# A change to a kernel

A Trainium2 kernel in Tile for eight cores. Each change is traced through the code before it is run; then its result is given, and at the end why.

## The inputs

From the reference program:

~~~python
D_MODEL = 1024
BATCH = 1
SEQ = 512
DEPTH = 1
HGRN_HEADS = 4
HGRN_HEAD_DIM = 128
HGRN_WIDTH = HGRN_HEADS * HGRN_HEAD_DIM
HGRN_CHUNK = 64
FOX_HEADS = 8
FOX_HEAD_DIM = 64
FOX_WIDTH = FOX_HEADS * FOX_HEAD_DIM
FOX_QBLOCK = 128
PEER_HEADS = 8
PEER_DK = 256
PEER_DK_HALF = PEER_DK // 2
N_KEYS = 128
N_EXPERTS = N_KEYS * N_KEYS
PEER_TOPK = 16
PEER_CHUNK = 128
RMS_EPS = 1e-6
_IN_SIZES = (HGRN_WIDTH, HGRN_WIDTH, HGRN_WIDTH, HGRN_WIDTH,
             FOX_WIDTH, FOX_WIDTH, FOX_WIDTH, FOX_HEADS,
             D_MODEL, D_MODEL)
IN_WIDTH = sum(_IN_SIZES)
IN_SPLITS = tuple(int(v) for v in np.cumsum(_IN_SIZES)[:-1])
kernel_name = "hgrn2_fox_gated_peer_block"
_drawn_inputs = setup_float32
def setup_float32(seed: int = 0) -> dict:
    key = jax.random.key(0)
    ks = jax.random.split(key, 16)
    f32 = jnp.float32
    nrm = lambda k, shape, s: jax.random.normal(k, shape, f32) * s
    return {
        "x": nrm(ks[0], (BATCH, SEQ, D_MODEL), 1.0),
        "norm_mix_w": 1.0 + nrm(ks[1], (DEPTH, D_MODEL), 0.02),
        "w_in": nrm(ks[2], (DEPTH, D_MODEL, IN_WIDTH), D_MODEL ** -0.5),
        "hgrn_lb_logits": nrm(ks[3], (DEPTH + 1, HGRN_WIDTH), 0.5),
        "hgrn_norm_w": 1.0 + nrm(ks[4], (DEPTH, HGRN_WIDTH), 0.02),
        "fox_f_bias": 2.0 + nrm(ks[5], (DEPTH, FOX_HEADS), 0.5),
        "w_branch_hgrn": nrm(ks[6], (DEPTH, HGRN_WIDTH, D_MODEL), HGRN_WIDTH ** -0.5),
        "w_branch_fox": nrm(ks[7], (DEPTH, FOX_WIDTH, D_MODEL), FOX_WIDTH ** -0.5),
        "w_out": nrm(ks[8], (DEPTH, D_MODEL, D_MODEL), D_MODEL ** -0.5),
        "norm_ffn_w": 1.0 + nrm(ks[9], (DEPTH, D_MODEL), 0.02),
        "peer_w_q": nrm(ks[10], (DEPTH, D_MODEL, PEER_HEADS * PEER_DK), D_MODEL ** -0.5),
        "peer_sub_keys": nrm(ks[11], (DEPTH, PEER_HEADS, 2, N_KEYS, PEER_DK_HALF), PEER_DK_HALF ** -0.5),
        "peer_u": nrm(ks[12], (DEPTH, N_EXPERTS, D_MODEL), D_MODEL ** -0.5),
        "peer_v": nrm(ks[13], (DEPTH, N_EXPERTS, D_MODEL), 0.5),
        "norm_final_w": 1.0 + nrm(ks[14], (D_MODEL,), 0.02),
    }
def setup_float32(seed=0):
    import zlib
    import numpy as np
    out = dict(_drawn_inputs(seed))
    spreads = {}
    factors = {'hgrn_norm_w': 3.012, 'norm_final_w': 2.874}
    for name, (base, spread) in spreads.items():
        noise = np.random.default_rng([zlib.crc32(name.encode()), seed]).standard_normal(out[name].shape)
        drawn = base * np.exp(spread * noise) if base else spread * noise
        out[name] = __import__('jax').numpy.asarray(drawn.astype(out[name].dtype))
    for name, factor in factors.items():
        out[name] = (out[name] * factor).astype(out[name].dtype)
    return out
def setup_inputs():
    return {k: jnp.asarray(v).astype(jnp.bfloat16) for k, v in setup_float32(0).items()}
~~~

## The kernel

This version passes the check below.

~~~python
import concourse.bass as bass
from concourse import mybir
from concourse.kernels.custom_comms.mesh import (
    tile_mesh_allgather_device,
    tile_mesh_alltoall_device,
    tile_mesh_einops_device,
    tile_mesh_reducescatter_device,
)
BF = mybir.dt.bfloat16
F32 = mybir.dt.float32
U32 = mybir.dt.uint32
A = mybir.AluOpType
AF = mybir.ActivationFunctionType
AX = mybir.AxisListType
RG = [list(range(8))]
ALL = ("core_a", "core_b", "hbm")
NQ = 4
def input_shard_spec():
    return {
        "hgrn_lb_logits": (None, ("core_a", "core_b")),
        "hgrn_norm_w": (None, ALL),
        "fox_f_bias": (None, ALL),
        "peer_w_q": (None, None, ALL),
        "peer_sub_keys": (None, ALL, None, None, None),
        "peer_u": (None, ALL, None),
        "peer_v": (None, ALL, None),
    }
def kernel(tc, ins, outs):
    nc = tc.nc
    V, S, G, PE, SP = nc.vector, nc.scalar, nc.gpsimd, nc.tensor, nc.sync
    pid = SP.partition_id()
    x = ins["x"]
    def after_dep(inst, before):
        tc.add_manual_dep(inst.ins, before.ins.name, mybir.DependencyInfo(mybir.DependencyClass.Sync, mybir.DependencyReason.DATA))
    w_in = ins["w_in"]
    with (
        tc.sbuf_pool(name="keep", bufs=1) as keep,
        tc.psum_pool(name="ps", bufs=1) as ps,
    ):
        def bank(dt=F32, tag="mx"):
            n = 512 if dt == F32 else 1024
            return ps.tile([128, n], dt, tag=tag, name=tag, bufs={"mx": 4, "ut": 2, "v": 2}[tag])
        ident = keep.tile([128, 128], BF, name="ident")
        G.memset(ident[:], 1.0)
        G.affine_select(ident[:], ident[:], pattern=[[-1, 128]], compare_op=A.is_equal, fill=0.0, base=0, channel_multiplier=1)
        epst = keep.tile([128, 1], F32, name="epst")
        V.memset(epst[:], 1e-6)
        mhalf = keep.tile([128, 4], F32, name="mhalf")
        V.memset(mhalf[:], -0.5)
        warm = keep.tile([128, 1], F32, name="warm")
        S.activation(warm[:], epst[:], AF.Silu)
        man = tc.manual_schedule(engines={V.engine})
        man.__enter__()
        peer_cm = tc.sbuf_pool(name="mixp", bufs=1)
        mp = peer_cm.__enter__()
        xt = [mp.tile([128, 1024], BF, name=f"x{i}", tag=f"x{i}") for i in range(4)]
        wn8 = mp.tile([8, 128], BF, name="wn8")
        for i in range(4):
            (SP if i % 2 == 0 else S).dma_start(out=xt[i][:], in_=x[0, 128 * i:128 * i + 128, :])
            if i == 1:
                S.dma_start(out=wn8[:], in_=ins["norm_mix_w"][0].rearrange("(k p) -> k p", k=8))
        wst = mp.tile([128, 8, 712], BF, name="wst")
        wv = mp.tile([128, 8, 192], BF, name="wv")
        def wcols(off, n):
            return w_in[0, :, bass.ds(off, n)].rearrange("(k p) c -> p k c", p=128)
        head = (pid // 2) * 128
        par = (pid % 2) * 64
        SP.dma_start(out=wst[:, :, 0:64], in_=wcols(pid * 64 + 2048, 64))
        SP.dma_start(out=wst[:, :, 64:128], in_=wcols(pid * 64 + 1536, 64))
        SP.dma_start(out=wst[:, :, 128:256], in_=wcols(head, 128))
        SP.dma_start(out=wst[:, :, 256:384], in_=wcols(head + 512, 128))
        SP.dma_start(out=wst[:, :, 384:448], in_=wcols(pid * 64 + 2560, 64))
        SP.dma_start(out=wst[:, :, 448:449], in_=wcols(pid + 3584, 1))
        SP.dma_start(out=wv[:, :, 0:64], in_=wcols(head + 1088 - par, 64))
        SP.dma_start(out=wv[:, :, 64:128], in_=wcols(pid * 64 + 1024, 64))
        SP.dma_start(out=wv[:, :, 128:192], in_=wcols(pid * 64 + 3072, 64))
        SP.dma_start(out=wst[:, :, 456:584], in_=wcols(pid * 128 + 3592, 128))
        SP.dma_start(out=wst[:, :, 584:712], in_=wcols(pid * 128 + 4616, 128))
        lbt = mp.tile([128, 2], BF, name="lbt")
        S.dma_start(out=lbt[:], in_=ins["hgrn_lb_logits"].rearrange("a c -> c a"))
        nwt = mp.tile([128, 1], BF, name="nwt")
        S.dma_start(out=nwt[64:128, :], in_=ins["hgrn_norm_w"].rearrange("a c -> c a"))
        fbt = mp.tile([128, 1], BF, name="fbt")
        S.dma_start(out=fbt[64:65, :], in_=ins["fox_f_bias"][:, :])
        wq = keep.tile([128, 8, 256], BF, name="wq")
        SP.dma_start(out=wq[:], in_=ins["peer_w_q"][0].rearrange("(k p) n -> p k n", p=128))
        keys = keep.tile([128, 2, 128], BF, name="keys")
        SP.dma_start(out=keys[:], in_=ins["peer_sub_keys"][0, 0].rearrange("a n d -> n a d"))
        ut = keep.tile([128, 8, 2048], BF, name="ut")
        us = []
        def load_u(es):
            for e in es:
                u = keep.tile([128, 1024], BF, tag="us", name="us", bufs=8)
                SP.dma_start(out=u[:], in_=ins["peer_u"][0, 128 * e:128 * e + 128, :])
                us.append(u)
        load_u(range(8))
        wab = mp.tile([128, 8, 1024], BF, name="wab")
        SP.dma_start(out=wab[0:64], in_=ins["w_branch_fox"][0].rearrange("(s p) n -> p s n", p=64))
        SP.dma_start(out=wab[64:128], in_=ins["w_branch_hgrn"][0].rearrange("(s p) n -> p s n", p=64))
        wout = mp.tile([128, 8, 1024], BF, name="wout")
        SP.dma_start(out=wout[:], in_=ins["w_out"][0].rearrange("(k p) n -> p k n", p=128))
        xown = mp.tile([64, 1024], BF, name="xown")
        for q in range(NQ):
            SP.dma_start(out=xown[q::4, :], in_=x[0, bass.ds(pid * 64 + 16 * q, 16), :])
        wfb = mp.tile([64, 1024], BF, name="wfb")
        SP.dma_start(out=wfb[:], in_=ins["norm_ffn_w"][0:1, :].partition_broadcast(64))
        load_u(range(8, 16))
        xT = mp.tile([128, 8, 512], BF, name="xT")
        ssq = mp.tile([128, 4], F32, name="ssq")
        rst = mp.tile([128, 4], F32, name="rst")
        junk = mp.tile([128, 1024], BF, name="junk")
        identf = mp.tile([128, 128], F32, name="identf")
        ones = mp.tile([128, 512], BF, name="ones")
        V.memset(ones[:], 1.0)
        fmask = mp.tile([128, 128], BF, name="fmask")
        V.memset(fmask[:], 0.0)
        hmask = mp.tile([128, 32], F32, name="hmask")
        V.memset(hmask[:], 1.0)
        vblk = mp.tile([128, 4, 4, 128], BF, name="vblk")
        V.memset(vblk[:], 0.0)
        V.tensor_copy(identf[:], ident[:])
        onef = mp.tile([128, 128], F32, name="onef")
        V.memset(onef[:], 1.0)
        pwn = bank(BF, "ut")
        PE.transpose(pwn[:, 0:8], wn8[:], ident[0:8, 0:8])
        wcol = mp.tile([128, 8], BF, name="wcol")
        V.tensor_copy(wcol[:], pwn[:, 0:8])
        pts = []
        for i in range(4):
            S.activation(junk[:], xt[i][:], AF.Square, accum_out=ssq[:, i:i + 1])
            pt = bank(BF)
            for k in range(8):
                PE.transpose(pt[:, 128 * k:128 * k + 128], xt[i][:, 128 * k:128 * k + 128], ident[:])
            V.tensor_tensor(xT[:, :, 128 * i:128 * i + 128], pt[:].rearrange("p (k t) -> p k t", k=8), wcol[:].unsqueeze(2).to_broadcast([128, 8, 128]), op=A.mult)
        prb = bank(F32, "ut")
        dg = mp.tile([128, 4, 128], F32, name="dg", tag="thf")
        V.tensor_scalar(rst[:], ssq[:], 1.0 / 1024, 1e-6, op0=A.mult, op1=A.add)
        G.tensor_tensor(rst[:], rst[:], mhalf[:], op=A.pow)
        for i in range(4):
            V.tensor_scalar(dg[:, i, :], identf[:], rst[:, i:i + 1], None, op0=A.mult)
            PE.matmul(prb[:, 128 * i:128 * i + 128], lhsT=onef[:], rhs=dg[:, i, :], start=True, stop=True)
        rbc = mp.tile([128, 512], F32, name="rbc")
        S.copy(rbc[:], prb[:])
        for j in range(4):
            G.affine_select(hmask[32 * j:32 * j + 32, :], hmask[32 * j:32 * j + 32, :], pattern=[[1, 32]], compare_op=A.is_ge, fill=0.0, base=0, channel_multiplier=-1)
        G.affine_select(fmask[:], fmask[:], pattern=[[-1, 128]], compare_op=A.is_ge, fill=-1e30, base=0, channel_multiplier=1)
        stb = mp.tile([128, 4, 128], BF, name="stb")
        G.memset(stb[:], 0.0)
        def proj(lo, n):
            p = bank()
            for k in range(8):
                PE.matmul(p[0:n, :], lhsT=wst[:, k, lo:lo + n], rhs=xT[:, k, :], start=(k == 0), stop=(k == 7))
            return p
        lb = mp.tile([128, 4], F32, name="lb")
        V.tensor_tensor(lb[:, 0:1], lbt[:, 0:1], lbt[:, 1:2], op=A.subtract)
        S.activation(lb[:, 1:2], lb[:, 0:1], AF.Tanh, scale=0.5)
        V.tensor_scalar(lb[:, 2:3], lb[:, 1:2], 0.25, 0.75, op0=A.mult, op1=A.add)
        V.tensor_scalar(lb[:, 3:4], lb[:, 1:2], -0.25, 0.25, op0=A.mult, op1=A.add)
        lbA, lbB = lb[:, 2:3], lb[:, 3:4]
        nlbB = mp.tile([128, 1], F32, name="nlbB")
        V.tensor_scalar(nlbB[:], lbB, -1.0, None, op0=A.mult)
        man.__exit__(None, None, None)
        def rs(out, p, lo=0, hi=128, **kw):
            return V.tensor_tensor(out, p[lo:hi, :], rbc[lo:hi, :], op=A.mult)
        pqg = proj(0, 128)
        fq = mp.tile([64, 512], BF, name="fq")
        V.scalar_tensor_tensor(fq[:], pqg[0:64, :], 0.125, rbc[0:64, :], op0=A.mult, op1=A.mult)
        sgz = mp.tile([128, 512], F32, name="sgz", tag="sc", bufs=2)
        rs(sgz[64:128, :], pqg, 64, 128)
        sg = mp.tile([128, 512], BF, name="sg")
        S.activation(sg[64:128, :].rearrange("p (s t q) -> p s q t", s=8, q=4), sgz[64:128, :].rearrange("p (s q t) -> p s q t", s=8, q=4), AF.Silu)
        pq = proj(128, 128)
        sqz = mp.tile([128, 512], F32, name="sqz", tag="sc", bufs=2)
        rs(sqz[:], pq)
        sq = mp.tile([128, 512], BF, name="sq")
        S.activation(sq[:], sqz[:], AF.Silu)
        pf = proj(256, 128)
        thf = mp.tile([128, 512], F32, name="thf", tag="thf")
        rs(thf[:], pf)
        last_silu = S.activation(thf[:], thf[:], AF.Tanh, scale=0.5)
        kk = mp.tile([128, 512], BF, name="kk")
        V.tensor_scalar(kk[:], thf[:], nlbB[:], lbB, op0=A.mult, op1=A.add)
        pk = proj(384, 65)
        fk = mp.tile([64, 512], BF, name="fk")
        rs(fk[:], pk, 0, 64)
        zf = mp.tile([128, 4, 512], F32, name="zf")
        rs(zf[64:65, 0, :], pk, 64, 65)
        V.tensor_scalar(zf[64:65, 0, :], zf[64:65, 0, :], fbt[64:65, :], None, op0=A.add)
        vh = mp.tile([128, 4, 128], BF, name="vh")
        vf = mp.tile([128, 4, 64], BF, name="vf")
        for i2 in range(2):
            pv = bank()
            for i in (2 * i2, 2 * i2 + 1):
                o = 192 * (i % 2)
                for k in range(8):
                    PE.matmul(pv[:, o:o + 192], lhsT=xT[:, k, 128 * i:128 * i + 128], rhs=wv[:, k, :], start=(k == 0), stop=(k == 7))
            for i in (2 * i2, 2 * i2 + 1):
                o = 192 * (i % 2)
                S.mul(vh[:, i, :], pv[:, o:o + 128], rst[:, i:i + 1])
                V.tensor_scalar(vf[:, i, :], pv[:, o + 128:o + 192], rst[:, i:i + 1], None, op0=A.mult)
        for j in range(4):
            G.tensor_copy(vblk[32 * j:32 * j + 32, :, j, :], vh[32 * j:32 * j + 32, :, :])
        gab = mp.tile([128, 8, 2, 64], BF, name="gab")
        for g in range(2):
            pg = proj(456 + 128 * g, 128)
            V.tensor_tensor(gab[:, :, g, :].rearrange("p s (t q) -> p s q t", q=4), pg[:].rearrange("p (s q t) -> p s q t", s=8, q=4), rbc[:].rearrange("p (s q t) -> p s q t", s=8, q=4), op=A.mult)
        gr = mp.tile([128, 8, 2, 64], BF, name="gr")
        tile_mesh_alltoall_device(tc, gr[:].rearrange("p s g t -> p s (g t)"), gab[:].rearrange("p s g t -> p s (g t)"), replica_groups=RG)
        lf = mp.tile([128, 512], F32, name="lf", tag="x0")
        i0 = S.activation(lf[:], thf[:], AF.Ln, bias=lbA, scale=lbB)
        L = mp.tile([128, 16, 32], F32, name="L", tag="x1")
        V.tensor_tensor_scan(L[:].rearrange("p c t -> p (c t)"), ones[:], lf[:], 0.0, op0=A.mult, op1=A.add)
        Lr = mp.tile([128, 16, 32], F32, name="Lr", tag="x2")
        V.tensor_tensor(Lr[:], L[:], L[:, :, 15:16].to_broadcast([128, 16, 32]), op=A.subtract)
        Lr2 = Lr[:].rearrange("p c t -> p (c t)")
        eq = mp.tile([128, 512], BF, name="eq")
        S.activation(eq[:], Lr2, AF.Exp)
        ek = mp.tile([128, 512], BF, name="ek")
        S.activation(ek[:], Lr2, AF.Exp, scale=-1.0)
        qd = mp.tile([128, 512], BF, name="qd")
        V.tensor_tensor(qd[:], sq[:], eq[:], op=A.mult)
        kd = mp.tile([128, 512], BF, name="kd")
        V.tensor_tensor(kd[:], kk[:], ek[:], op=A.mult)
        Fc = mp.tile([128, 15], F32, name="Fc")
        V.tensor_tensor(Fc[:].unsqueeze(2), L[:, 1:16, 15:16], L[:, 0:15, 15:16], op=A.subtract)
        S.activation(Fc[:], Fc[:], AF.Exp)
        ptk = bank(BF)
        for i in range(4):
            PE.transpose(ptk[:, 128 * i:128 * i + 128], kd[:, 128 * i:128 * i + 128], ident[:])
        kdn = mp.tile([128, 512], BF, name="kdn")
        V.tensor_copy(kdn[:], ptk[:, 0:512])
        psc = bank()
        for i in range(4):
            PE.matmul(psc[:, 128 * i:128 * i + 128], lhsT=kd[:, 128 * i:128 * i + 128], rhs=qd[:, 128 * i:128 * i + 128], start=True, stop=True)
        psc3 = psc[:].rearrange("p (i t) -> p i t", i=4)
        for j in range(4):
            r = slice(32 * j, 32 * j + 32)
            V.tensor_tensor(stb[r, :, 32 * j:32 * j + 32], psc3[r, :, 32 * j:32 * j + 32], hmask[r, :].unsqueeze(1).to_broadcast([32, 4, 32]), op=A.mult)
        Q = [None] * 16
        R = [None] * 16
        for i in range(4):
            pkv = bank()
            PE.matmul(pkv[:], lhsT=kdn[:, 128 * i:128 * i + 128], rhs=vblk[:, i].rearrange("p j v -> p (j v)"), start=True, stop=True)
            for j in range(4):
                c = 4 * i + j
                if c == 15:
                    break
                Q[c] = mp.tile([128, 128], F32, tag="Q", name="Q", bufs=3)
                if c == 0:
                    V.tensor_copy(Q[c][:], pkv[:, 0:128])
                else:
                    V.scalar_tensor_tensor(Q[c][:], Q[c - 1][:], Fc[:, c - 1:c], pkv[:, 128 * j:128 * j + 128], op0=A.mult, op1=A.add)
                R[c + 1] = mp.tile([128, 128], BF, tag="R", name="R", bufs=15)
                S.mul(R[c + 1][:], Q[c][:], Fc[:, c:c + 1])
        po = bank()
        for i in range(4):
            PE.matmul(po[:, 128 * i:128 * i + 128], lhsT=vh[:, i, :], rhs=stb[:, i, :], start=True, stop=False)
            for j in range(4):
                c = 4 * i + j
                if c:
                    PE.matmul(po[:, 32 * c:32 * c + 32], lhsT=R[c][:], rhs=qd[:, 32 * c:32 * c + 32], start=False, stop=(j == 3))
        osq = mp.tile([128, 512], BF, name="osq")
        S.activation(osq[:], po[:], AF.Square)
        pss = bank()
        PE.matmul(pss[:], lhsT=ones[:, 0:128], rhs=osq[:], start=True, stop=True)
        orr = mp.tile([128, 512], F32, name="orr")
        S.activation(orr[64:128], pss[64:128, :], AF.Ln, bias=epst[64:128, :], scale=1.0 / 128)
        S.activation(orr[64:128], orr[64:128], AF.Exp, scale=-0.5)
        ab = mp.tile([128, 8, 64], BF, name="ab")
        ab4 = ab[:].rearrange("p s (t q) -> p s q t", q=4)
        def perm(ap):
            return ap.rearrange("p (s q t) -> p s q t", s=8, q=4)
        ot = mp.tile([128, 512], F32, name="ot")
        V.tensor_tensor(ot[64:128].rearrange("p (s t q) -> p s q t", s=8, q=4), perm(po[64:128, :]), perm(orr[64:128]), op=A.mult)
        V.scalar_tensor_tensor(ab[64:128].rearrange("p s t -> p (s t)"), ot[64:128], nwt[64:128, :], sg[64:128, :], op0=A.mult, op1=A.mult)
        z = zf[64:65]
        V.tensor_scalar(z[:, 1, :], z[:, 0, :], -1.0, None, op0=A.mult)
        V.tensor_tensor(z[:, 1, :], z[:, 0, :], z[:, 1, :], op=A.max)
        i1 = S.activation(z[:, 1, :], z[:, 1, :], AF.Exp, scale=-1.0)
        after_dep(i1, last_silu)
        S.activation(z[:, 1, :], z[:, 1, :], AF.Ln, bias=1.0)
        V.scalar_tensor_tensor(z[:, 2, :], z[:, 0, :], 0.0, z[:, 1, :], op0=A.min, op1=A.subtract)
        V.tensor_tensor_scan(z[:, 3, :], ones[64:65, :], z[:, 2, :], 0.0, op0=A.mult, op1=A.add)
        pcb = bank(F32, "v")
        PE.matmul(pcb[:], lhsT=onef[64:65, :], rhs=z[:, 3, :], start=True, stop=True)
        cb = mp.tile([128, 512], F32, name="cb", tag="x3")
        S.copy(cb[:], pcb[:])
        mxs = mp.tile([128, 12], F32, name="mxs")
        PT = mp.tile([128, 4, 4, 128], BF, name="PT")
        for i in range(4):
            n = 128 * (i + 1)
            pS = bank(F32, "v")
            PE.matmul(pS[:, 0:n], lhsT=fq[:, 128 * i:n], rhs=fk[:, 0:n], start=True, stop=False)
            PE.matmul(pS[:, n - 128:n], lhsT=ident[:], rhs=fmask[:], start=False, stop=True)
            sc = mp.tile([128, 512], F32, tag="sc", name="sc", bufs=2)
            V.tensor_tensor(sc[:, 0:n], pS[:, 0:n], cb[:, 0:n], op=A.subtract)
            V.tensor_reduce(mxs[:, i:i + 1], sc[:, 0:n], axis=AX.X, op=A.max, negate=True)
            P = mp.tile([128, 512], BF, tag="P", name="P", bufs=2)
            S.activation(P[:, 0:n], sc[:, 0:n], AF.Exp, bias=mxs[:, i:i + 1], accum_out=mxs[:, 4 + i:5 + i])
            V.reciprocal(mxs[:, 8 + i:9 + i], mxs[:, 4 + i:5 + i])
            V.tensor_scalar(P[:, 0:n], P[:, 0:n], mxs[:, 8 + i:9 + i], None, op0=A.mult)
            ptp = bank(BF, "v")
            for j in range(i + 1):
                PE.transpose(ptp[:, 128 * j:128 * j + 128], P[:, 128 * j:128 * j + 128], ident[:])
            V.tensor_copy(PT[:, 0:i + 1, i, :], ptp[:, 0:n].rearrange("p (j t) -> p j t", t=128))
        pob = bank(F32, "v")
        for j in range(4):
            PE.matmul(pob[0:64, 128 * j:512], lhsT=vf[:, j, :], rhs=PT[:, j, j:4, :].rearrange("p i t -> p (i t)"), start=(j == 0), stop=(j == 3))
        S.copy(ab4[0:64], perm(pob[0:64, :]))
        rab = mp.tile([128, 8, 64], BF, name="rab")
        tile_mesh_alltoall_device(tc, rab[:], ab[:], replica_groups=RG)
        pa, pb = bank(), bank()
        for k in range(8):
            for s in range(8):
                PE.matmul(pa[:, 64 * k:64 * k + 64], lhsT=wab[64:128, s, 128 * k:128 * k + 128], rhs=rab[64:128, s, :], start=(s == 0), stop=(s == 7))
            for s in range(8):
                PE.matmul(pb[:, 64 * k:64 * k + 64], lhsT=wab[0:64, s, 128 * k:128 * k + 128], rhs=rab[0:64, s, :], start=(s == 0), stop=(s == 7))
        S.activation(gr[:], gr[:], AF.Tanh, scale=0.5)
        m1 = mp.tile([128, 8, 64], BF, name="m1")
        m2 = mp.tile([128, 8, 64], BF, name="m2")
        for hh in range(2):
            ks = slice(4 * hh, 4 * hh + 4)
            cs = slice(256 * hh, 256 * hh + 256)
            V.scalar_tensor_tensor(m1[:, ks, :], gr[:, ks, 0, :], 1.0, pa[:, cs].rearrange("p (k t) -> p k t", k=4), op0=A.add, op1=A.mult)
            V.scalar_tensor_tensor(m2[:, ks, :], gr[:, ks, 1, :], 1.0, pb[:, cs].rearrange("p (k t) -> p k t", k=4), op0=A.add, op1=A.mult)
            V.tensor_tensor(m1[:, ks, :], m1[:, ks, :], m2[:, ks, :], op=A.add)
        h2 = keep.tile([64, 1024], F32, name="h2")
        ph = [bank(), bank()]
        for hh in range(2):
            for k in range(8):
                PE.matmul(ph[hh][0:64, :], lhsT=m1[:, k, :], rhs=wout[:, k, 512 * hh:512 * hh + 512], start=(k == 0), stop=(k == 7))
            V.scalar_tensor_tensor(h2[:, 512 * hh:512 * hh + 512], ph[hh][0:64, :], 0.5, xown[:, 512 * hh:512 * hh + 512], op0=A.mult, op1=A.add)
        st2 = keep.tile([64, 4], F32, name="st2")
        S.activation(junk[0:64, :], h2[:], AF.Square, accum_out=st2[:, 0:1])
        V.tensor_scalar(st2[:, 1:2], st2[:, 0:1], 1.0 / 1024, 1e-6, op0=A.mult, op1=A.add)
        G.tensor_tensor(st2[:, 1:2], st2[:, 1:2], mhalf[0:64, 0:1], op=A.pow)
        h2d = nc.dram_tensor("h2d", [NQ, 16, 1024], F32)
        h2c = [keep.tile([128, 128], F32, name=f"h2c{q}") for q in range(NQ)]
        xn2 = mp.tile([64, 1024], BF, name="xn2")
        V.scalar_tensor_tensor(xn2[:], h2[:], st2[:, 1:2], wfb[:], op0=A.mult, op1=A.mult)
        pt2 = bank(BF)
        for k in range(8):
            PE.transpose(pt2[:, 64 * k:64 * k + 64], xn2[:, 128 * k:128 * k + 128], ident[0:64, 0:64])
        x2s = mp.tile([128, 512], BF, name="x2s")
        V.tensor_copy(x2s[:], pt2[:, 0:512])
        x2 = keep.tile([128, 8, 512], BF, name="x2")
        tile_mesh_allgather_device(tc, x2[:].rearrange("p k (r t) -> p k r t", r=8), x2s[:].rearrange("p (k t) -> p k t", k=8), "R p k t -> S p k R t", replica_groups=RG)
        ptq = [bank(BF, "ut"), bank(BF, "ut")]
        wqT = keep.tile([128, 2, 1024], BF, name="wqT")
        for p in range(2):
            for k in range(8):
                PE.transpose(ptq[p][:, 128 * k:128 * k + 128], wq[:, k, 128 * p:128 * p + 128], ident[:])
            S.copy(wqT[:, p, :], ptq[p][:])
        pkT = bank(BF, "ut")
        keyT = keep.tile([128, 2, 128], BF, name="keyT")
        for p in range(2):
            PE.transpose(pkT[:, 128 * p:128 * p + 128], keys[:, p, :], ident[:])
        V.tensor_copy(keyT[:].rearrange("p a n -> p (a n)"), pkT[:, 0:256])
        wsc = keep.tile([128, 8, 256], BF, name="wsc")
        for k2 in range(4):
            pw = bank(F32, "ut")
            for kk2 in range(2):
                k = 2 * k2 + kk2
                for p in range(2):
                    PE.matmul(pw[:, 256 * kk2 + 128 * p:256 * kk2 + 128 * p + 128], lhsT=wqT[:, p, 128 * k:128 * k + 128], rhs=keyT[:, p, :], start=True, stop=True)
            S.copy(wsc[:, 2 * k2:2 * k2 + 2, :].rearrange("p k n -> p (k n)"), pw[:])
        for e in range(16):
            pu = bank(BF, "ut")
            for k in range(8):
                PE.transpose(pu[:, 128 * k:128 * k + 128], us[e][:, 128 * k:128 * k + 128], ident[:])
            pu3 = pu[:].rearrange("p (k n) -> p k n", k=8)
            V.tensor_copy(ut[:, 0:4, 128 * e:128 * e + 128], pu3[:, 0:4, :])
            S.copy(ut[:, 4:8, 128 * e:128 * e + 128], pu3[:, 4:8, :])
        peer_cm.__exit__(None, None, None)
        with tc.sbuf_pool(name="peer", bufs=1, reuse_waits="tile") as pp:
            iot = pp.tile([128, 128, 16], BF, name="iot")
            G.iota(iot[:], pattern=[[1, 128], [0, 16]], base=0, channel_multiplier=0, allow_small_or_imprecise_dtypes=True)
            iob = pp.tile([128, 16], F32, name="iob")
            G.iota(iob[:], pattern=[[1, 16]], base=0, channel_multiplier=0, allow_small_or_imprecise_dtypes=True)
            s0a = pp.tile([128, NQ, 256], F32, name="s0a")
            for q2 in range(2):
                pss2 = bank()
                for q in (2 * q2, 2 * q2 + 1):
                    for k in range(8):
                        mm = PE.matmul(pss2[:, 256 * (q % 2):256 * (q % 2) + 256], lhsT=x2[:, k, q::4], rhs=wsc[:, k, :], start=(k == 0), stop=(k == 7))
                        first_mm = mm if q + k == 0 else first_mm
                    S.copy(s0a[:, q, :], pss2[:, 256 * (q % 2):256 * (q % 2) + 256])
            vt = pp.tile([128, 16, 1024], BF, name="vt")
            for q in range(NQ):
                d = SP.dma_start(out=h2d[q], in_=h2[q::4, :])
                after_dep(d, first_mm)
            for q in range(NQ):
                S.dma_start(out=h2c[q][:], in_=h2d[q].rearrange("t (b n) -> (t b) n", b=8))
            cidx = [None] * NQ
            def topk(q):
                s0 = s0a[:, q].rearrange("p (a n) -> p a n", a=2)
                s1 = pp.tile([128, 2, 128], F32, tag="s1", name="s1", bufs=1)
                vv = pp.tile([128, 2, 16], F32, tag="vv", name="vv", bufs=2)
                ix = pp.tile([128, 2, 16], U32, tag="ix", name="ix", bufs=2)
                two = range(2)
                for p in two:
                    V.max(vv[:, p, 0:8], s0[:, p, :])
                for p in two:
                    V.match_replace(s1[:, p, :], vv[:, p, 0:8], s0[:, p, :], -3e38)
                for p in two:
                    V.max(vv[:, p, 8:16], s1[:, p, :])
                for p in two:
                    V.max_index(ix[:, p, 0:8], vv[:, p, 0:8], s0[:, p, :])
                ca = pp.tile([128, 16, 16], F32, tag="ca", name="ca", bufs=1)
                V.tensor_tensor(ca[:], vv[:, 0, :].unsqueeze(2).to_broadcast([128, 16, 16]), vv[:, 1:2, :].to_broadcast([128, 16, 16]), op=A.add)
                for p in two:
                    V.max_index(ix[:, p, 8:16], vv[:, p, 8:16], s1[:, p, :])
                ixf = pp.tile([128, 2, 16], BF, tag="ixf", name="ixf", bufs=2)
                ca2 = ca[:].rearrange("p a b -> p (a b)")
                cb2 = pp.tile([128, 256], F32, tag="cb2", name="cb2", bufs=1)
                tv = pp.tile([128, 16], F32, tag="tv", name="tv", bufs=2)
                ti = pp.tile([128, 16], U32, tag="ti", name="ti", bufs=2)
                gt = pp.tile([128, 3, 16], F32, tag="gt", name="gt", bufs=2)
                gs = pp.tile([128, 2], F32, tag="gs", name="gs", bufs=2)
                V.max(tv[:, 0:8], ca2)
                V.tensor_copy(ixf[:], ix[:])
                V.match_replace(cb2[:], tv[:, 0:8], ca2, -3e38)
                V.max_index(ti[:, 0:8], tv[:, 0:8], ca2)
                V.max(tv[:, 8:16], cb2[:])
                jk = pp.tile([128, 2, 16], U32, tag="jk", name="jk", bufs=2)
                V.max_index(ti[:, 8:16], tv[:, 8:16], cb2[:])
                V.tensor_scalar(gt[:, 0, :], tv[:], tv[:, 0:1], None, op0=A.subtract)
                S.activation(gt[:, 0, :], gt[:, 0, :], AF.Tanh, scale=0.5)
                V.tensor_scalar(jk[:, 0, :], ti[:], 4, None, op0=A.logical_shift_right)
                V.tensor_scalar(jk[:, 1, :], ti[:], 15, None, op0=A.bitwise_and)
                eqt = pp.tile([128, 2, 16, 16], BF, tag="eqt", name="eqt", bufs=1)
                co = pp.tile([128, 3, 16], BF, tag="co", name="co", bufs=2)
                V.tensor_tensor(eqt[:], jk[:].unsqueeze(3).to_broadcast([128, 2, 16, 16]), iob[:].unsqueeze(1).unsqueeze(1).to_broadcast([128, 2, 16, 16]), op=A.is_equal)
                V.tensor_scalar(gt[:, 1, :], gt[:, 0, :], -1.0, 1.0, op0=A.mult, op1=A.add)
                V.tensor_tensor(eqt[:], eqt[:], ixf[:].unsqueeze(2).to_broadcast([128, 2, 16, 16]), op=A.mult)
                V.reciprocal(gt[:, 1, :], gt[:, 1, :])
                with nc.allow_low_precision(reason="exact small integers, one nonzero term each"):
                    V.tensor_reduce(co[:, 0:2, :], eqt[:], axis=AX.X, op=A.add)
                V.scalar_tensor_tensor(gt[:, 2, :], gt[:, 0, :], 1.0, gt[:, 1, :], op0=A.add, op1=A.mult)
                V.tensor_reduce(gs[:, 0:1], gt[:, 2, :], axis=AX.X, op=A.add)
                V.reciprocal(gs[:, 1:2], gs[:, 0:1])
                V.tensor_scalar(co[:, 2, :], gt[:, 2, :], gs[:, 1:2], None, op0=A.mult)
                rc = pp.tile([16, 8, 48], BF, tag="rc", name="rc", bufs=2)
                tile_mesh_einops_device(tc, rc[:], co[:].rearrange("p a b -> p (a b)"), rearrange="R (S i) c -> S i R c", replica_groups=RG, stream="idx")
                cidx[q] = rc
            grt = [None] * NQ
            hot = [None] * NQ
            def gates_a(q):
                rc = cidx[q]
                rt = pp.tile([16, 3, 128], BF, tag="rt", name="rt", bufs=2)
                V.tensor_copy(rt[:].rearrange("p v (r k) -> p r v k", r=8), rc[:].rearrange("p r (v k) -> p r v k", v=3))
                pti = bank(BF, "ut")
                for v in range(3):
                    PE.transpose(pti[:, 16 * v:16 * v + 16], rt[:, v, :], ident[0:16, 0:16])
                it = pp.tile([128, 3, 16], BF, tag="it", name="it", bufs=2)
                V.tensor_copy(it[:].rearrange("p v i -> p (v i)"), pti[:, 0:48])
                oq = pp.tile([128, 128, 16], BF, tag="oq", name="oq", bufs=2)
                op_ = pp.tile([128, 128, 16], BF, tag="op", name="op", bufs=2)
                V.tensor_tensor(oq[:], iot[:], it[:, 1:2, :].to_broadcast([128, 128, 16]), op=A.is_equal)
                V.tensor_tensor(op_[:], iot[:], it[:, 0:1, :].to_broadcast([128, 128, 16]), op=A.is_equal)
                V.tensor_tensor(op_[:], op_[:], it[:, 2:3, :].to_broadcast([128, 128, 16]), op=A.mult)
                hot[q] = (oq, op_)
            def gates_b(q):
                oq, op_ = hot[q]
                gsd = pp.tile([128, 8, 16, 16], BF, tag="gsd", name="gsd", bufs=2)
                for t4 in range(4):
                    pg = bank(F32, "ut")
                    for t in range(4):
                        i = 4 * t4 + t
                        PE.matmul(pg[:, 128 * t:128 * t + 128], lhsT=oq[:, :, i], rhs=op_[:, :, i], start=True, stop=True)
                    S.copy(gsd[:, :, :, 4 * t4:4 * t4 + 4].rearrange("p s a t -> p (s a) t"), pg[:].rearrange("p (t e) -> p e t", t=4))
                gq = pp.tile([128, 8, 256], BF, tag="gq", name="gq", bufs=NQ)
                tile_mesh_alltoall_device(tc, gq[:], gsd[:].rearrange("p s a t -> p s (a t)"), replica_groups=RG, stream="g")
                grt[q] = gq
            at = pp.tile([128, 16, 4, 128], BF, name="at", tag="at")
            last_mm = [None]
            def upart(es):
                for e in es:
                    pu = bank()
                    for k in range(8):
                        mm = PE.matmul(pu[:], lhsT=ut[:, k, 128 * e:128 * e + 128], rhs=x2[:, k, :], start=(k == 0), stop=(k == 7))
                    if e < 8:
                        d = SP.dma_start(out=vt[:, 2 * e:2 * e + 2, :], in_=ins["peer_v"][0, 256 * e:256 * e + 256, :].rearrange("(a p) d -> p a d", p=128))
                        after_dep(d, first_mm if e == 0 else last_mm[0])
                    last_mm[0] = mm
                    S.activation(at[:, e].rearrange("p q m -> p m q"), pu[:].rearrange("p (m q) -> p m q", q=4), AF.Gelu)
            wts = [None] * NQ
            def weigh(q, hh):
                if hh == 0:
                    wts[q] = pp.tile([128, 16, 8, 16], BF, tag="wt", name="wt", bufs=2)
                es = slice(8 * hh, 8 * hh + 8)
                V.tensor_tensor(wts[q][:, es], at[:, es, q, :].rearrange("p a (r t) -> p a r t", r=8), grt[q][:].rearrange("p r (a t) -> p a r t", a=16)[:, es], op=A.mult)
            def vhalf(q, ys, hh):
                wt = wts[q]
                py = bank(F32, "v")
                for e in range(16):
                    PE.matmul(py[:], lhsT=wt[:, e].rearrange("p r t -> p (r t)"), rhs=vt[:, e, 512 * hh:512 * hh + 512], start=(e == 0), stop=(e == 15))
                (S.copy if hh == 0 else V.tensor_copy)(ys[:, 512 * hh:512 * hh + 512], py[:])
            def vsend(q, ys):
                yr = pp.tile([128, 128], BF, tag="yr", name="yr", bufs=2)
                tile_mesh_reducescatter_device(tc, yr[:], ys[:], "R (S t) (b n) -> S (t b) n", {"b": 8}, replica_groups=RG)
                return yr
            def finish(q, yr):
                V.tensor_tensor(h2c[q][:], h2c[q][:], yr[:], op=A.add)
                jk2 = pp.tile([128, 128], BF, tag="jk2", name="jk2", bufs=2)
                st3 = pp.tile([128, 3], F32, tag="st3", name="st3", bufs=2)
                S.activation(jk2[:], h2c[q][:], AF.Square, accum_out=st3[:, 0:1])
                prs = bank()
                PE.matmul(prs[:, 0:1], lhsT=blk[:].rearrange("p g j -> p (g j)"), rhs=st3[:, 0:1], start=True, stop=True)
                V.tensor_scalar(st3[:, 1:2], prs[:, 0:1], 1.0 / 1024, 1e-6, op0=A.mult, op1=A.add)
                G.tensor_tensor(st3[:, 2:3], st3[:, 1:2], mhalf[:, 0:1], op=A.pow)
                yo = pp.tile([128, 128], BF, tag="yo", name="yo", bufs=2)
                V.scalar_tensor_tensor(yo[:], h2c[q][:], st3[:, 2:3], wlb[:], op0=A.mult, op1=A.mult)
                ya = pp.tile([128, 8, 128], BF, tag="ya", name="ya", bufs=2)
                tile_mesh_allgather_device(tc, ya[:], yo[:], "R p f -> S p R f", replica_groups=RG, stream="ag")
                SP.dma_start(out=outs[0][0].rearrange("(r q t) (b n) -> q (t b) r n", r=8, q=4, b=8)[q], in_=ya[:])
            blk = pp.tile([128, 16, 8], F32, name="blk")
            G.memset(blk[:], 1.0)
            G.affine_select(blk[:], blk[:], pattern=[[-8, 16], [0, 8]], compare_op=A.is_ge, fill=0.0, base=0, channel_multiplier=1)
            G.affine_select(blk[:], blk[:], pattern=[[8, 16], [0, 8]], compare_op=A.is_ge, fill=0.0, base=7, channel_multiplier=-1)
            man = tc.manual_schedule(engines={V.engine})
            man.__enter__()
            yst = [pp.tile([128, 1024], BF, tag="ys", name="ys", bufs=2) for _ in range(2)] * 2
            topk(0)
            upart(range(0, 4))
            topk(1)
            upart(range(4, 6))
            gates_a(0)
            upart(range(6, 8))
            gates_b(0)
            topk(2)
            upart(range(8, 11))
            gates_a(1)
            upart(range(11, 13))
            gates_b(1)
            topk(3)
            wlb = pp.tile([128, 128], BF, name="wlb")
            for t in range(16):
                d = SP.dma_start(out=wlb[8 * t:8 * t + 8, :], in_=ins["norm_final_w"].rearrange("(b n) -> b n", b=8))
                after_dep(d, last_mm[0])
            weigh(0, 0)
            upart(range(13, 16))
            gates_a(2)
            weigh(0, 1)
            vhalf(0, yst[0], 0)
            gates_b(2)
            gates_a(3)
            weigh(1, 0)
            weigh(1, 1)
            vhalf(0, yst[0], 1)
            y0 = vsend(0, yst[0])
            gates_b(3)
            vhalf(1, yst[1], 0)
            weigh(2, 0)
            weigh(2, 1)
            vhalf(1, yst[1], 1)
            y1 = vsend(1, yst[1])
            vhalf(2, yst[2], 0)
            weigh(3, 0)
            weigh(3, 1)
            vhalf(2, yst[2], 1)
            finish(0, y0)
            y2 = vsend(2, yst[2])
            vhalf(3, yst[3], 0)
            finish(1, y1)
            vhalf(3, yst[3], 1)
            finish(2, y2)
            y3 = vsend(3, yst[3])
            finish(3, y3)
            man.__exit__(None, None, None)
~~~

## The check

Each version is built for the chip and then run in the instruction-level simulator with its race detector on. The run must end, and the outputs must be finite and agree with the reference within bounds. A version can fail by a data race, a semaphore race, a deadlock, NaN or inf, wrong values, a read of memory that it has not written, or a refusal by the build. The simulator fills memory that was never written with NaN and refuses most reads of bytes that still belong to an earlier tile. Tile gives a tile its slot at its first write; tiles of one tag take their slots in the order in which the code first writes them, while other ready work may be reordered; a deadlock over slots is found when the kernel is built.

## Change 1, to the kernel above

~~~diff
--- before.py
+++ after.py
@@ -30,6 +30,9 @@
     V, S, G, PE, SP = nc.vector, nc.scalar, nc.gpsimd, nc.tensor, nc.sync
     pid = SP.partition_id()
     x = ins["x"]
+    def later(inst, before):
+        tc.add_manual_dep(inst.ins, before.ins.name, mybir.DependencyInfo(mybir.DependencyClass.NoSync, mybir.DependencyReason.DATA))
+        return inst
     def after_dep(inst, before):
         tc.add_manual_dep(inst.ins, before.ins.name, mybir.DependencyInfo(mybir.DependencyClass.Sync, mybir.DependencyReason.DATA))
     w_in = ins["w_in"]
@@ -47,9 +50,8 @@
         V.memset(epst[:], 1e-6)
         mhalf = keep.tile([128, 4], F32, name="mhalf")
         V.memset(mhalf[:], -0.5)
-        warm = keep.tile([128, 1], F32, name="warm")
-        S.activation(warm[:], epst[:], AF.Silu)
-        man = tc.manual_schedule(engines={V.engine})
+        S.preload_act_table_set("silu_and_others")
+        man = tc.manual_schedule(engines={V.engine, PE.engine})
         man.__enter__()
         peer_cm = tc.sbuf_pool(name="mixp", bufs=1)
         mp = peer_cm.__enter__()
@@ -99,19 +101,25 @@
         SP.dma_start(out=wab[64:128], in_=ins["w_branch_hgrn"][0].rearrange("(s p) n -> p s n", p=64))
         wout = mp.tile([128, 8, 1024], BF, name="wout")
         SP.dma_start(out=wout[:], in_=ins["w_out"][0].rearrange("(k p) n -> p k n", p=128))
-        xown = mp.tile([64, 1024], BF, name="xown")
-        for q in range(NQ):
-            SP.dma_start(out=xown[q::4, :], in_=x[0, bass.ds(pid * 64 + 16 * q, 16), :])
-        wfb = mp.tile([64, 1024], BF, name="wfb")
-        SP.dma_start(out=wfb[:], in_=ins["norm_ffn_w"][0:1, :].partition_broadcast(64))
+        xown = mp.tile([128, 512], BF, name="xown")
+        wfb = mp.tile([128, 512], BF, name="wfb")
+        for hh in range(2):
+            for q in range(NQ):
+                SP.dma_start(out=xown[64 * hh + q:64 * hh + 64:4, :], in_=x[0, bass.ds(pid * 64 + 16 * q, 16), 512 * hh:512 * hh + 512])
+            SP.dma_start(out=wfb[64 * hh:64 * hh + 64, :], in_=ins["norm_ffn_w"][0:1, 512 * hh:512 * hh + 512].partition_broadcast(64))
         load_u(range(8, 16))
+        ones = mp.tile([128, 512], BF, name="ones")
+        V.memset(ones[:], 1.0)
+        pwarm = bank(F32, "v")
+        def keep_warm(n):
+            for _ in range(n):
+                PE.matmul(pwarm[:], lhsT=ones[:, 0:128], rhs=ones[:], start=True, stop=True)
+        keep_warm(8)
         xT = mp.tile([128, 8, 512], BF, name="xT")
         ssq = mp.tile([128, 4], F32, name="ssq")
         rst = mp.tile([128, 4], F32, name="rst")
         junk = mp.tile([128, 1024], BF, name="junk")
         identf = mp.tile([128, 128], F32, name="identf")
-        ones = mp.tile([128, 512], BF, name="ones")
-        V.memset(ones[:], 1.0)
         fmask = mp.tile([128, 128], BF, name="fmask")
         V.memset(fmask[:], 0.0)
         hmask = mp.tile([128, 32], F32, name="hmask")
@@ -131,16 +139,13 @@
             pt = bank(BF)
             for k in range(8):
                 PE.transpose(pt[:, 128 * k:128 * k + 128], xt[i][:, 128 * k:128 * k + 128], ident[:])
+            keep_warm(1)
             V.tensor_tensor(xT[:, :, 128 * i:128 * i + 128], pt[:].rearrange("p (k t) -> p k t", k=8), wcol[:].unsqueeze(2).to_broadcast([128, 8, 128]), op=A.mult)
-        prb = bank(F32, "ut")
-        dg = mp.tile([128, 4, 128], F32, name="dg", tag="thf")
-        V.tensor_scalar(rst[:], ssq[:], 1.0 / 1024, 1e-6, op0=A.mult, op1=A.add)
-        G.tensor_tensor(rst[:], rst[:], mhalf[:], op=A.pow)
-        for i in range(4):
-            V.tensor_scalar(dg[:, i, :], identf[:], rst[:, i:i + 1], None, op0=A.mult)
-            PE.matmul(prb[:, 128 * i:128 * i + 128], lhsT=onef[:], rhs=dg[:, i, :], start=True, stop=True)
-        rbc = mp.tile([128, 512], F32, name="rbc")
-        S.copy(rbc[:], prb[:])
+        pair = mp.tile([128, 128], F32, name="pair")
+        G.tensor_copy(pair[:, 0:64], identf[:, 0:64])
+        G.tensor_copy(pair[:, 64:128], identf[:, 64:128])
+        G.tensor_copy(pair[64:128, 0:64], identf[64:128, 64:128])
+        G.tensor_copy(pair[0:64, 64:128], identf[0:64, 0:64])
         for j in range(4):
             G.affine_select(hmask[32 * j:32 * j + 32, :], hmask[32 * j:32 * j + 32, :], pattern=[[1, 32]], compare_op=A.is_ge, fill=0.0, base=0, channel_multiplier=-1)
         G.affine_select(fmask[:], fmask[:], pattern=[[-1, 128]], compare_op=A.is_ge, fill=-1e30, base=0, channel_multiplier=1)
@@ -151,6 +156,16 @@
             for k in range(8):
                 PE.matmul(p[0:n, :], lhsT=wst[:, k, lo:lo + n], rhs=xT[:, k, :], start=(k == 0), stop=(k == 7))
             return p
+        pqg = proj(0, 128)
+        prb = bank(F32, "ut")
+        dg = mp.tile([128, 4, 128], F32, name="dg", tag="thf")
+        V.tensor_scalar(rst[:], ssq[:], 1.0 / 1024, 1e-6, op0=A.mult, op1=A.add)
+        G.tensor_tensor(rst[:], rst[:], mhalf[:], op=A.pow)
+        for i in range(4):
+            V.tensor_scalar(dg[:, i, :], identf[:], rst[:, i:i + 1], None, op0=A.mult)
+            PE.matmul(prb[:, 128 * i:128 * i + 128], lhsT=onef[:], rhs=dg[:, i, :], start=True, stop=True)
+        rbc = mp.tile([128, 512], F32, name="rbc")
+        S.copy(rbc[:], prb[:])
         lb = mp.tile([128, 4], F32, name="lb")
         V.tensor_tensor(lb[:, 0:1], lbt[:, 0:1], lbt[:, 1:2], op=A.subtract)
         S.activation(lb[:, 1:2], lb[:, 0:1], AF.Tanh, scale=0.5)
@@ -162,7 +177,6 @@
         man.__exit__(None, None, None)
         def rs(out, p, lo=0, hi=128, **kw):
             return V.tensor_tensor(out, p[lo:hi, :], rbc[lo:hi, :], op=A.mult)
-        pqg = proj(0, 128)
         fq = mp.tile([64, 512], BF, name="fq")
         V.scalar_tensor_tensor(fq[:], pqg[0:64, :], 0.125, rbc[0:64, :], op0=A.mult, op1=A.mult)
         sgz = mp.tile([128, 512], F32, name="sgz", tag="sc", bufs=2)
@@ -186,6 +200,7 @@
         zf = mp.tile([128, 4, 512], F32, name="zf")
         rs(zf[64:65, 0, :], pk, 64, 65)
         V.tensor_scalar(zf[64:65, 0, :], zf[64:65, 0, :], fbt[64:65, :], None, op0=A.add)
+        exp_set = later(S.preload_act_table_set("natural_log_exp_and_others"), last_silu)
         vh = mp.tile([128, 4, 128], BF, name="vh")
         vf = mp.tile([128, 4, 64], BF, name="vf")
         for i2 in range(2):
@@ -208,6 +223,7 @@
         tile_mesh_alltoall_device(tc, gr[:].rearrange("p s g t -> p s (g t)"), gab[:].rearrange("p s g t -> p s (g t)"), replica_groups=RG)
         lf = mp.tile([128, 512], F32, name="lf", tag="x0")
         i0 = S.activation(lf[:], thf[:], AF.Ln, bias=lbA, scale=lbB)
+        later(i0, exp_set)
         L = mp.tile([128, 16, 32], F32, name="L", tag="x1")
         V.tensor_tensor_scan(L[:].rearrange("p c t -> p (c t)"), ones[:], lf[:], 0.0, op0=A.mult, op1=A.add)
         Lr = mp.tile([128, 16, 32], F32, name="Lr", tag="x2")
@@ -265,7 +281,7 @@
         PE.matmul(pss[:], lhsT=ones[:, 0:128], rhs=osq[:], start=True, stop=True)
         orr = mp.tile([128, 512], F32, name="orr")
         S.activation(orr[64:128], pss[64:128, :], AF.Ln, bias=epst[64:128, :], scale=1.0 / 128)
-        S.activation(orr[64:128], orr[64:128], AF.Exp, scale=-0.5)
+        last_norm = S.activation(orr[64:128], orr[64:128], AF.Exp, scale=-0.5)
         ab = mp.tile([128, 8, 64], BF, name="ab")
         ab4 = ab[:].rearrange("p s (t q) -> p s q t", q=4)
         def perm(ap):
@@ -277,7 +293,7 @@
         V.tensor_scalar(z[:, 1, :], z[:, 0, :], -1.0, None, op0=A.mult)
         V.tensor_tensor(z[:, 1, :], z[:, 0, :], z[:, 1, :], op=A.max)
         i1 = S.activation(z[:, 1, :], z[:, 1, :], AF.Exp, scale=-1.0)
-        after_dep(i1, last_silu)
+        later(i1, exp_set)
         S.activation(z[:, 1, :], z[:, 1, :], AF.Ln, bias=1.0)
         V.scalar_tensor_tensor(z[:, 2, :], z[:, 0, :], 0.0, z[:, 1, :], op0=A.min, op1=A.subtract)
         V.tensor_tensor_scan(z[:, 3, :], ones[64:65, :], z[:, 2, :], 0.0, op0=A.mult, op1=A.add)
@@ -296,7 +312,7 @@
             V.tensor_tensor(sc[:, 0:n], pS[:, 0:n], cb[:, 0:n], op=A.subtract)
             V.tensor_reduce(mxs[:, i:i + 1], sc[:, 0:n], axis=AX.X, op=A.max, negate=True)
             P = mp.tile([128, 512], BF, tag="P", name="P", bufs=2)
-            S.activation(P[:, 0:n], sc[:, 0:n], AF.Exp, bias=mxs[:, i:i + 1], accum_out=mxs[:, 4 + i:5 + i])
+            last_exp = S.activation(P[:, 0:n], sc[:, 0:n], AF.Exp, bias=mxs[:, i:i + 1], accum_out=mxs[:, 4 + i:5 + i])
             V.reciprocal(mxs[:, 8 + i:9 + i], mxs[:, 4 + i:5 + i])
             V.tensor_scalar(P[:, 0:n], P[:, 0:n], mxs[:, 8 + i:9 + i], None, op0=A.mult)
             ptp = bank(BF, "v")
@@ -315,7 +331,8 @@
                 PE.matmul(pa[:, 64 * k:64 * k + 64], lhsT=wab[64:128, s, 128 * k:128 * k + 128], rhs=rab[64:128, s, :], start=(s == 0), stop=(s == 7))
             for s in range(8):
                 PE.matmul(pb[:, 64 * k:64 * k + 64], lhsT=wab[0:64, s, 128 * k:128 * k + 128], rhs=rab[0:64, s, :], start=(s == 0), stop=(s == 7))
-        S.activation(gr[:], gr[:], AF.Tanh, scale=0.5)
+        gelu_set = later(later(S.preload_act_table_set("gelu_and_others"), last_exp), last_norm)
+        later(S.activation(gr[:], gr[:], AF.Tanh, scale=0.5), gelu_set)
         m1 = mp.tile([128, 8, 64], BF, name="m1")
         m2 = mp.tile([128, 8, 64], BF, name="m2")
         for hh in range(2):
@@ -324,27 +341,29 @@
             V.scalar_tensor_tensor(m1[:, ks, :], gr[:, ks, 0, :], 1.0, pa[:, cs].rearrange("p (k t) -> p k t", k=4), op0=A.add, op1=A.mult)
             V.scalar_tensor_tensor(m2[:, ks, :], gr[:, ks, 1, :], 1.0, pb[:, cs].rearrange("p (k t) -> p k t", k=4), op0=A.add, op1=A.mult)
             V.tensor_tensor(m1[:, ks, :], m1[:, ks, :], m2[:, ks, :], op=A.add)
-        h2 = keep.tile([64, 1024], F32, name="h2")
-        ph = [bank(), bank()]
-        for hh in range(2):
-            for k in range(8):
-                PE.matmul(ph[hh][0:64, :], lhsT=m1[:, k, :], rhs=wout[:, k, 512 * hh:512 * hh + 512], start=(k == 0), stop=(k == 7))
-            V.scalar_tensor_tensor(h2[:, 512 * hh:512 * hh + 512], ph[hh][0:64, :], 0.5, xown[:, 512 * hh:512 * hh + 512], op0=A.mult, op1=A.add)
-        st2 = keep.tile([64, 4], F32, name="st2")
-        S.activation(junk[0:64, :], h2[:], AF.Square, accum_out=st2[:, 0:1])
-        V.tensor_scalar(st2[:, 1:2], st2[:, 0:1], 1.0 / 1024, 1e-6, op0=A.mult, op1=A.add)
-        G.tensor_tensor(st2[:, 1:2], st2[:, 1:2], mhalf[0:64, 0:1], op=A.pow)
+        h2 = keep.tile([128, 512], F32, name="h2")
+        ph = bank()
+        for k in range(8):
+            for hh in range(2):
+                wo = PE.matmul(ph[64 * hh:64 * hh + 64, :], lhsT=m1[:, k, :], rhs=wout[:, k, 512 * hh:512 * hh + 512], start=(k == 0), stop=(k == 7))
+        V.scalar_tensor_tensor(h2[:], ph[:], 0.5, xown[:], op0=A.mult, op1=A.add)
+        st2 = keep.tile([128, 4], F32, name="st2")
+        S.activation(junk[:, 0:512], h2[:], AF.Square, accum_out=st2[:, 0:1])
+        pst = bank()
+        PE.matmul(pst[:, 0:1], lhsT=pair[:], rhs=st2[:, 0:1], start=True, stop=True)
+        V.tensor_scalar(st2[:, 1:2], pst[:, 0:1], 1.0 / 1024, 1e-6, op0=A.mult, op1=A.add)
+        G.tensor_tensor(st2[:, 1:2], st2[:, 1:2], mhalf[:, 0:1], op=A.pow)
         h2d = nc.dram_tensor("h2d", [NQ, 16, 1024], F32)
         h2c = [keep.tile([128, 128], F32, name=f"h2c{q}") for q in range(NQ)]
-        xn2 = mp.tile([64, 1024], BF, name="xn2")
+        xn2 = mp.tile([128, 512], BF, name="xn2")
         V.scalar_tensor_tensor(xn2[:], h2[:], st2[:, 1:2], wfb[:], op0=A.mult, op1=A.mult)
         pt2 = bank(BF)
-        for k in range(8):
-            PE.transpose(pt2[:, 64 * k:64 * k + 64], xn2[:, 128 * k:128 * k + 128], ident[0:64, 0:64])
-        x2s = mp.tile([128, 512], BF, name="x2s")
-        V.tensor_copy(x2s[:], pt2[:, 0:512])
+        for k in range(4):
+            xtr = PE.transpose(pt2[:, 128 * k:128 * k + 128], xn2[:, 128 * k:128 * k + 128], ident[:])
+        x2s = mp.tile([128, 8, 64], BF, name="x2s")
+        V.tensor_copy(x2s[:].rearrange("p (h k) t -> p k h t", h=2), pt2[:, 0:512].rearrange("p (k h t) -> p k h t", k=4, h=2))
         x2 = keep.tile([128, 8, 512], BF, name="x2")
-        tile_mesh_allgather_device(tc, x2[:].rearrange("p k (r t) -> p k r t", r=8), x2s[:].rearrange("p (k t) -> p k t", k=8), "R p k t -> S p k R t", replica_groups=RG)
+        tile_mesh_allgather_device(tc, x2[:].rearrange("p k (r t) -> p k r t", r=8), x2s[:], "R p k t -> S p k R t", replica_groups=RG)
         ptq = [bank(BF, "ut"), bank(BF, "ut")]
         wqT = keep.tile([128, 2, 1024], BF, name="wqT")
         for p in range(2):
@@ -367,7 +386,9 @@
         for e in range(16):
             pu = bank(BF, "ut")
             for k in range(8):
-                PE.transpose(pu[:, 128 * k:128 * k + 128], us[e][:, 128 * k:128 * k + 128], ident[:])
+                tr = PE.transpose(pu[:, 128 * k:128 * k + 128], us[e][:, 128 * k:128 * k + 128], ident[:])
+                if k == 0 and e >= 8:
+                    later(tr, wo if e < 12 else xtr)
             pu3 = pu[:].rearrange("p (k n) -> p k n", k=8)
             V.tensor_copy(ut[:, 0:4, 128 * e:128 * e + 128], pu3[:, 0:4, :])
             S.copy(ut[:, 4:8, 128 * e:128 * e + 128], pu3[:, 4:8, :])
@@ -387,8 +408,9 @@
                     S.copy(s0a[:, q, :], pss2[:, 256 * (q % 2):256 * (q % 2) + 256])
             vt = pp.tile([128, 16, 1024], BF, name="vt")
             for q in range(NQ):
-                d = SP.dma_start(out=h2d[q], in_=h2[q::4, :])
-                after_dep(d, first_mm)
+                for hh in range(2):
+                    d = SP.dma_start(out=h2d[q][:, 512 * hh:512 * hh + 512], in_=h2[64 * hh + q:64 * hh + 64:4, :])
+                    after_dep(d, first_mm)
             for q in range(NQ):
                 S.dma_start(out=h2c[q][:], in_=h2d[q].rearrange("t (b n) -> (t b) n", b=8))
             cidx = [None] * NQ
@@ -533,20 +555,20 @@
             gates_a(1)
             upart(range(11, 13))
             gates_b(1)
+            weigh(0, 0)
             topk(3)
             wlb = pp.tile([128, 128], BF, name="wlb")
             for t in range(16):
                 d = SP.dma_start(out=wlb[8 * t:8 * t + 8, :], in_=ins["norm_final_w"].rearrange("(b n) -> b n", b=8))
                 after_dep(d, last_mm[0])
-            weigh(0, 0)
             upart(range(13, 16))
+            weigh(0, 1)
             gates_a(2)
-            weigh(0, 1)
             vhalf(0, yst[0], 0)
+            weigh(1, 0)
+            weigh(1, 1)
             gates_b(2)
             gates_a(3)
-            weigh(1, 0)
-            weigh(1, 1)
             vhalf(0, yst[0], 1)
             y0 = vsend(0, yst[0])
             gates_b(3)
@@ -558,13 +580,13 @@
             vhalf(2, yst[2], 0)
             weigh(3, 0)
             weigh(3, 1)
+            finish(0, y0)
             vhalf(2, yst[2], 1)
-            finish(0, y0)
             y2 = vsend(2, yst[2])
             vhalf(3, yst[3], 0)
             finish(1, y1)
             vhalf(3, yst[3], 1)
+            y3 = vsend(3, yst[3])
             finish(2, y2)
-            y3 = vsend(3, yst[3])
             finish(3, y3)
             man.__exit__(None, None, None)
~~~

### Trace

1. Hunks in order:
   - A new helper `later` adds a NoSync edge and returns the instruction.
   - `warm` is replaced by `S.preload_act_table_set`, and the first manual region now covers V and PE.
   - `xown` and `wfb` become [128,512], loaded in halves.
   - `ones` moves up; `pwarm` (tag "v") and `keep_warm` are new.
   - `pair` [128,128] F32 is built on G.
   - `pqg = proj(0, 128)` moves into the manual region, ahead of the `rst`/`dg`/`prb`/`rbc` block.
   - Preloads `exp_set` and `gelu_set` are added, and `i0`, `i1` and the gate Tanh are tied to them.
   - `h2`, `st2`, `xn2` are folded to 128 partitions and `x2s` becomes [128,8,64]; `ph` becomes one bank and `pst` is new.
   - The `us` transposes for e >= 8 gain edges to `wo` or `xtr`.
   - The `h2d` stores are split in two.
   - In the last manual region `weigh`, `finish` and `vsend` calls move.

2. Can PE and V block each other in the first manual region?
   - PE order: 8 warm matmuls, the `wn8` transposes, four times (8 transposes, 1 warm), `pqg`, four `prb` matmuls. V order: memsets starting with `ones`, `identf`, `onef`, `wcol`, four `xT` products, `rst`, four `dg`, the `lb` lines.
   - Warm matmuls read only `ones`, written by V's first entry there.
   - Tag "mx" has 4 slots. The four `pt` tiles fill them; `pqg` is fifth and needs `pt` 0 released by the first `xT` product, which waits only on PE's first eight transposes and `wcol`.
   - `prb` takes the second "ut" slot after `pwn`. V's `dg` waits on G's pow, which waits on `rst` and `ssq`; none needs `prb`. Each order always points backwards, so there is no cycle.

3. Does `pwarm` disturb a later "v" tile? It is written only by PE with start=True and never read. Its last access is the fourth `keep_warm(1)`. Next in the tag are `pcb` and then `pS`; with two slots, `pS` or `pcb` reuses the bank after release, and both are first written by PE with start=True. No stale byte or bit survives into a result.

4. `dg` and `thf` share a one-slot tag. `dg` is read by the `prb` matmuls in the region; `thf` is first written by `rs(thf[:], pf)`, after them in code and dependent on `rbc`, hence on `prb`. The slot frees in time.

5. Who writes all of `pair`? `pair[:, 0:64]` and `pair[:, 64:128]` copy `identf` on all 128 partitions, so every byte is written. Then `pair[64:128, 0:64]` takes `identf[64:128, 64:128]`, setting (64+i, i), and `pair[0:64, 64:128]` takes `identf[0:64, 0:64]`, setting (i, 64+i). The matrix is one exactly where p%64 equals j%64. Sources and destinations start on the same partitions in SBUF, legal for G; Tile tracks the overwrites.

6. Can two interleaved groups share the bank `ph`? The sequence is k=0 hh=0 start on partitions 0-63, k=0 hh=1 start on 64-127, and so on to k=7. The question is whether the second start clears the first group's bits. The Trainium skill's PSUM page says the zero region is the bank times the 32-partition quadrants written: quadrants 0,1 against 2,3. They are disjoint, so both sums accumulate. It also says different column tiles may access one bank; these are column tiles 0 and 64 on the same 128 rows. The output is 512 fp32, exactly 2 KiB.

7. Folded layout. Row 64*hh+r of `h2` holds features 512*hh to 512*hh+511 of token slot r. `xown[64 * hh + q:64 * hh + 64:4]` is 16 rows: for hh=1, q=3, rows 67, 71, ..., 127. They receive x rows pid*64+48..63, columns 512..1023. Slot 4t+q is token 16q+t, the permutation `perm` gives to `ab`. `wfb` uses the same halves, and eight plus two DMAs cover both tiles.

8. Norm: `st2[:, 0:1]` is a half-row sum. `pst[:, 0:1]` = pair^T times it is the sum of rows r and r+64, on both. V reads one PSUM input, G reads SBUF `st2` and `mhalf[:, 0:1]`; 1/1024 is still the right divisor. The fp32 matmul has both operands F32.

9. Transpose: for k=3, `xn2[:, 384:512]` lands in `pt2[:, 384:512]` with column h*64+t, holding feature 512h+384+n. The copy puts (k,h,t) into `x2s[:, h*4+k, t]`; for h=1, k=3 that is block 7, features 896..1023. That is exactly what the old loop over eight k produced. Shape [128,8,64] suits the allgather unchanged.

10. `h2d[q][:, 512 * hh:...]` takes `h2[64 * hh + q:64 * hh + 64:4, :]`: 16 rows of 512, matching. Both halves precede the `h2c` read in code and overlap it, so Tile's access tracking orders them. `h2` is in `keep`, so closing `mixp` does not touch it.

11. Losing the Sync edge on `i1`: its only purpose was ordering on S. Its operands are ordered by `zf` writes, so no data edge disappears. A Silu scheduled after `exp_set` could lack its table; the skill's ScalarE page says the compiler puts a load before each activation that needs one. A preload writes no tile. The set name "silu_and_others" is not listed there; the Trainium skill does not say whether it exists.

12. Do the new transpose edges hold a slot needed upstream? For e=8 only k=0 carries the edge to `wo`. The path to `wo` and `xtr` uses `rab`, `pa`, `pb`, `ph`, `pst`, `pt2`, all "mx". The second `load_u` needs the transposes of e=0..7, which carry no edge. No circle forms.

13. Last region on V. `weigh(0, 0)` needs `at` 0..7 and `grt[0]`, both issued earlier. `weigh(1, *)` needs `at` through 15 and `grt[1]`, from `gates_b(1)`. Two `wt` slots hold q=0,1; q=2 still follows `vhalf(0, ., 1)`.
   - `yr` has two slots. `vsend(2)` reuses y0's, read in `finish(0)`, which is earlier. `vsend(3)` reuses y1's, and `finish(1, y1)` precedes it although `finish(2)` now follows. `finish(0)` before `vhalf(2, ., 1)` waits only on `vsend(0)`.
   - The collective internals are not printed; call order stays identical on all cores.

14. Space shrinks: `xown`, `wfb`, `xn2`, `h2` halve, while `pair` adds 512 bytes per partition. No sum is needed.

15. The riskiest new access is the pair of interleaved groups in `ph`, closed by the disjoint output slices `ph[64 * hh:64 * hh + 64, :]`. The remaining doubts are the preload call and unseen collective internals; nothing printed fails. The forecast is a pass.

Verdict before the run: it passes the check (chance of passing: 82 in 100).

### Result

The version passed the check.

## Why change 1 passed

A near version read memory that it had not written, or went out of bounds:

~~~text
concourse.bass_interp.WorkerFailure: Worker process crashed during simulation: 2 (exit code 1), 6 (exit code 1), 7 (exit code 1), 8 (exit code 1)
Worker 2 raised RuntimeError: Attempt to read data for sbuf tensor at_1132 (id: 145) accessed memory that's potentially conflicting with
- wout_168 (line 102, id: 31)
- xown_170 (line 104, id: 32)
(The other workers' errors are in this exception's `raised`, and on stderr.)
~~~

From that version to this one:

~~~diff
--- before.py
+++ after.py
@@ -558,5 +558,4 @@
             weigh(0, 0)
             topk(3)
-            weigh(0, 1)
             wlb = pp.tile([128, 128], BF, name="wlb")
             for t in range(16):
@@ -564,4 +563,5 @@
                 after_dep(d, last_mm[0])
             upart(range(13, 16))
+            weigh(0, 1)
             gates_a(2)
             vhalf(0, yst[0], 0)
~~~

It holds because each read of `at` comes, in code order, after the writes of the bytes it needs. The most fragile place is the moved `weigh` calls. `weigh(0, 1)` reads `at[:, es, q, :]` with `es = slice(8, 16)`, and `upart` writes one `at[:, e]` per trip. In this version `upart(range(13, 16))` stands just before `weigh(0, 1)`, so all sixteen blocks have been written. `weigh(0, 0)` needs only blocks 0 to 7, written by `upart(range(6, 8))` at the latest.

The near version differs only in that `weigh(0, 1)` stood after `topk(3)`, ahead of `upart(range(13, 16))`. Blocks 13, 14 and 15 then had no earlier writer for Tile to make the read wait on. `at` lies in pool `peer`, opened after `mixp` closed, so its unwritten bytes may still belong to `mixp` tiles.

The message fits: the read of `at_1132` conflicts with `wout_168` and `xown_170`, both `mixp` tiles. It does not name the reading instruction, but only `weigh` reads `at`, and `weigh(0, 1)` is the one call that the two versions place differently. The rule comes from the code and the message: a read traced before its write is not made to wait for that write. No chip run of either version is shown.

The trace in hindsight. The forecast was right, but the trace only partly closed the risk the near version shows. Step 13 checks `weigh(0, 0)` against blocks 0..7 and `weigh(1, *)` "through 15", yet omits `weigh(0, 1)`, the moved read with the narrowest margin. Step 15 ranks `ph` riskiest instead.

Step 13 is false in saying `finish(0)` "waits only on `vsend(0)`": it also reads `h2c[0]`, `blk` and `wlb`. Step 12 is false in counting `rab` among the "mx" tiles: it is an SBUF tile of pool `mixp`. Step 2 speaks of `wn8` transposes, but the code has one. No fault follows from these.

Step 11 left the set name open; the pass shows that the build accepts it. Step 13 rested on unseen collective internals, and steps 5 and 10 on Tile's tracking; the run settles these for the simulator, not the chip.

To carry over. When calls that consume slices of a shared tile are moved among calls that fill it, list the slices each read needs and confirm that every one is written earlier in code order. Check each half of a split read separately.
